# Forward pass of a hybrid attention, long-convolution and gated-MLP network

A Trainium2 kernel in Tile, and a series of changes to it. Each change is traced through the code, then its result is given.

The model runs two layers that combine a long convolution, differential attention and gated branches, and then a second stage with attention and FFN blocks. Most matrix products are split into high and low parts and summed by three matmuls each into PSUM banks; ACT and DVE evacuate and split, POOL supplies powers, and SP and POOL start the DMAs. Side work (`hyena_filter`, `spectra`, `heads`, `cond_cols`, the `rest()` of `make_h`) is written as generators in the queue `bg`, and the projections step through it by `tick`. Tiles come from tagged pools with fixed slot counts, such as three for `pm`, four for `w2` and `st`, and one for `po`. Tile orders accesses to a tile and makes a new tile wait until the readers of the slot's earlier tile are done.

## The inputs

The reference program's inputs, by name, type and shape:

~~~text
x: float32 [1, 256, 1024]
c: float32 [1, 1024]
ctx: float32 [1, 256, 1024]
c_ctx: float32 [1024]
ada_w: float32 [2, 1024, 3072]
ada_b: float32 [2, 3072]
norm_pre: float32 [2, 1024]
norm_post: float32 [2, 1024]
w_in: float32 [2, 1024, 8704]
da_lambda: float32 [2, 4, 64]
da_subln: float32 [2, 128]
hy_short_w: float32 [2, 3, 1536]
hy_short_b: float32 [2, 1536]
hy_f_w1: float32 [2, 33, 64]
hy_f_b1: float32 [2, 64]
hy_f_w2: float32 [2, 64, 64]
hy_f_b2: float32 [2, 64]
hy_f_w3: float32 [2, 64, 1024]
hy_f_freq: float32 [2, 2, 64]
hy_bias: float32 [2, 512]
gm_ln_g: float32 [2, 512]
gm_ln_b: float32 [2, 512]
gm_ws: float32 [2, 8, 128, 128]
gm_bs: float32 [2, 8, 128]
w_branch: float32 [2, 3, 512, 1024]
w_out: float32 [2, 1024, 1024]
ffn1_norm_2: float32 [2, 1024]
ffn1_w_gate_2: float32 [2, 1024, 2816]
ffn1_w_up_2: float32 [2, 1024, 2816]
ffn1_w_down_2: float32 [2, 2816, 1024]
mix_norm_2: float32 [2, 1024]
ffn2_norm_2: float32 [2, 1024]
ffn2_w_gate_2: float32 [2, 1024, 2816]
ffn2_w_up_2: float32 [2, 1024, 2816]
ffn2_w_down_2: float32 [2, 2816, 1024]
a_w_qkv_2: float32 [1, 1024, 3072]
a_w_o_2: float32 [1, 1024, 1024]
kv_norm_2: float32 [1024]
kv_w_2: float32 [1024, 2048]
b_w_q_2: float32 [1, 1024, 1024]
b_w_o_2: float32 [1, 1024, 1024]
final_norm_2: float32 [1024]
~~~

## The kernel

This version passes the check below. Parts that the changes do not touch are left out, as marked.

~~~python
import math
from contextlib import ExitStack, nullcontext
import numpy as np
import concourse.bass as bass
import concourse.tile as tile
from concourse import mybir
from concourse.masks import make_identity
from concourse._compat import with_exitstack
F32 = mybir.dt.float32
F32R = mybir.dt.float32r
BF16 = mybir.dt.bfloat16
AF = mybir.ActivationFunctionType
OP = mybir.AluOpType
AX = mybir.AxisListType
EPS = 1e-6
CK, CV, CQ, CGA, CHY, CGB, CGM, CGC, CMG = 0, 512, 1024, 1536, 2048, 3584, 4096, 5120, 5632
DFF = 2816
GAP = 2600.0
GAP2 = 1000.0
LAM_INIT = [0.8 - 0.6 * math.exp(-0.3 * l) for l in range(2)]
def r32(ap):
    return ap.bitcast(F32)
@with_exitstack
def model(ctx: ExitStack, tc: tile.TileContext, I, COL, out, dump=None):
    nc = tc.nc
    PE, ACT, DVE, POOL, SP = nc.tensor, nc.scalar, nc.vector, nc.gpsimd, nc.sync
    dump = dump or (lambda name, ap: None)
    keep = ctx.enter_context(tc.tile_pool(name="keep", bufs=1))
    wp = ctx.enter_context(tc.tile_pool(name="weights", bufs=1))
    psA = ctx.enter_context(tc.tile_pool(name="psA", bufs=4, space=bass.MemoryType.PSUM))
    psB = ctx.enter_context(tc.tile_pool(name="psB", bufs=1, space=bass.MemoryType.PSUM))
    def bank(shape=(128, 512), tag="aux"):
        return psB.tile(list(shape), F32, name=tag, tag=tag, bufs=2 if tag == "aux" else 1)
    def mbank():
        return psA.tile([128, 512], F32, name="mm", tag="mm")
# ... lines 36 to 41 left out
    def tick(ns):
        owed[0] = max(owed[0] - ns, 0.0) if bg else 0.0
        if bg and owed[0] == 0.0:
            step()
    def drain():
        while bg:
            step()
        owed[0] = 0.0
    ident = keep.tile([128, 128], F32, name="ident")
    make_identity(nc, ident)
    cols = keep.tile([128, I["cols"].shape[1]], F32, name="cols")
    SP.dma_start(cols, I["cols"])
    def col(name, l=None, n=None):
        o, w = COL[name if l is None else f"{name}{l}"]
        return cols[:, o:o + w] if n is None else cols[:, o + n:o + n + 1]
    mhalf = keep.tile([128, 8], F32, name="mhalf")
    POOL.memset(mhalf, -0.5)
    def xtile(shape=(128, 2, 1024), dt=F32):
        return keep.tile(list(shape), dt, name="xs", tag="xs")
    pool = ctx.enter_context(tc.tile_pool(name="work", bufs=1))
    def w2(shape=(128, 512)):
        return pool.tile(list(shape), F32, name="w2", tag="w2", bufs=4)
    def pm(shape=(128, 512)):
        return pool.tile(list(shape), F32, name="pm", tag="pm", bufs=3)
    def sqd(shape=(128, 256)):
        return pool.tile(list(shape), F32, name="sqd", tag="sqd", bufs=2)
    def small(w=1, tag="small"):
        return pool.tile([128, w], F32, name=tag, tag=tag, bufs=8)
    def slot(tag, shape, dt=F32):
        return pool.tile(shape, dt, name=tag, tag=tag, bufs=1)
    def st(shape, dt=F32R):
        return pool.tile(shape, dt, name="st", tag="st", bufs=4)
    last_split = [None, None]
    def split(hi, lo, src):
        last_split[:] = ACT.activation(hi, src, AF.Copy), DVE.tensor_tensor(lo, src, r32(hi), op=OP.subtract)
    rawalloc, hlalloc, early = [], [], []
    def rawload(W, k0, kbn, c0, n):
        raw = rawalloc.pop(0) if rawalloc else wp.tile([128, 4, 512], F32, name="raw", tag="raw", bufs=2)
        SP.dma_start(raw[:, :kbn, :n],
                     W[k0 * 128:(k0 + kbn) * 128, c0:c0 + n].rearrange("(k p) n -> p k n", p=128))
        return raw
    def wload(W, k0, kbn, c0, n):
        raw = rawload(W, k0, kbn, c0, n)
        got = []
        for s in range(0, kbn, 2):
# ... lines 87 to 89 left out
            else:
                hi = wp.tile([128, 2, 512], F32R, name="hi", tag="hi", bufs=4)
                lo = wp.tile([128, 2, 512], F32R, name="lo", tag="lo", bufs=4)
# ... lines 93 to 97 left out
    def mm3(o, xh, xl, hi, lo, start, stop):
        PE.matmul(o, lhsT=xh, rhs=hi, start=start, stop=False)
        PE.matmul(o, lhsT=xh, rhs=lo, start=False, stop=False)
        last_mm[0] = PE.matmul(o, lhsT=xl, rhs=hi, start=False, stop=stop)
    def lin(W, KB, c0, n, xs_, evac, tmajor=0, last=None, ready=lambda t: None):
        ps = [mbank() for _ in xs_]
        halves = []
# ... lines 105 to 132 left out
    def linT(W, KB, c0, nb, movs, T, evac, mid=None):
        per = 512 // T
        ps = [mbank() for _ in range((nb + per - 1) // per)]
        for k0 in range(0, KB, 4):
# ... lines 137 to 141 left out
            for which in [[p] for p in parts] if k0 == 0 and mid else [parts]:
                if k0 == 0 and mid and which[0] is parts[1]:
                    after = mid[0]()
                for half in halves:
                    for b in range(nb):
                        o = (b % per) * T
                        for kb, hi, lo in half:
                            wh, wl = hi[:, b * 128:(b + 1) * 128], lo[:, b * 128:(b + 1) * 128]
                            with after() if callable(after) else nullcontext():
                                for m, w, x in which:
                                    xh, xl = x(kb)
                                    p_ = ps[b // per][:, o + m:o + m + w]
                                    if len(xh.shape) == 3:
                                        p_ = p_.rearrange("p (u t) -> p u t", t=xh.shape[2])
                                    mm3_T(p_, wh, wl, xh, xl, kb == 0 and m == 0 and b % per == 0,
                                          kb == KB - 1 and m + w == T and (b % per == per - 1 or b == nb - 1), True)
                        tick(len(half) * T * 1.27 * len(which) / len(parts))
        for i, p in enumerate(ps):
# ... lines 160 to 166 left out
    def linM(W, c0, x, evac):
        raw = rawalloc.pop(0) if rawalloc else wp.tile([128, 4, 512], F32, name="raw", tag="raw", bufs=2)
        SP.dma_start(raw.rearrange("p a (b n) -> p (a b) n", n=256), W[:, c0:c0 + 256].rearrange("(k p) n -> p k n", p=128))
        ps = [mbank().rearrange("p (u t) -> p u t", t=256) for _ in range(2)]
        for s in (0, 1):
            hi = wp.tile([128, 2, 512], F32R, name="hi", tag="hi", bufs=4)
            lo = wp.tile([128, 2, 512], F32R, name="lo", tag="lo", bufs=4)
# ... lines 174 to 186 left out
    def joined(d, ps):
        ACT.activation(d, ps[:, 1, :], AF.Copy)
        DVE.tensor_tensor(d, d, ps[:, 0, :], op=OP.add)
    def transpose4(src, tag="tr"):
        ps = bank(tag=tag)
        for i, s in enumerate(src):
            PE.transpose(ps[:, i * 128:(i + 1) * 128], s, ident)
        return ps[:, :len(src) * 128].rearrange("p (a b) -> p a b", b=128)
    powers = []
    def rsqrt(a, b, eps, tag="rstd"):
        r = pool.tile([128, 1], F32, name=tag, tag=tag, bufs=8 if tag == "rstdb" else 6)
        if b is None:
            DVE.tensor_scalar(r, a, eps, None, op0=OP.add)
        else:
            DVE.scalar_tensor_tensor(r, a, eps, b, op0=OP.add, op1=OP.add)
        powers.append(POOL.tensor_tensor(r, r, mhalf[:, :1], op=OP.pow))
        return r
    def norm_rstd(src, xn):
        s2 = small(2)
        for q in range(2):
            ACT.activation(xn[q], src[:, q * 512:(q + 1) * 512], AF.Square, scale=1.0 / 32, accum_out=s2[:, q:q + 1])
        return rsqrt(s2[:, 0:1], s2[:, 1:2], EPS, "rstdb")
    def halves_of(h):
        return h if isinstance(h, tuple) else (h[:, 0], h[:, 1])
    def unit_tok(h, t):
        hi, lo = halves_of(h)
        return lambda kb: (hi[:, kb, t * 128:(t + 1) * 128], lo[:, kb, t * 128:(t + 1) * 128])
    def unit_T(h):
        return lambda kb: (h[:, 0, kb, :], h[:, 1, kb, :])
# ... lines 216 to 219 left out
    H = keep.tile([128, 2, 2, 8, 256], F32R, name="H")
    def second_half(*shape):
        n = math.prod(shape)
        names = "abcd"[:len(shape)]
        return H[:, 1].rearrange("p a k t -> p (a k t)")[:, :n].rearrange(
            f"p ({' '.join(names)}) -> p {' '.join(names)}", **dict(zip(names, shape)))
    def first():
        xin = I["x"][0].rearrange("(j p) d -> p j d", p=128)
        cin = I["ctx"][0].rearrange("(j p) d -> p j d", p=128)
        xs = xtile()
        SP.dma_start(xs, xin)
        crow = pool.tile([128, 2, 1024], F32, name="crow")
        ones = pool.tile([128, 128], F32, name="ones")
        POOL.memset(ones, 1.0)
        cfull = pool.tile([128, 8, 32], F32, name="cfull")
# ... lines 235 to 244 left out
        def ada(l, js, mod, full=False):
            for j in js:
                ps = mbank() if full is False else bank()
                for k0 in (0, 4):
                    if full is not False:
                        raw = full.pop(0) if isinstance(full, list) else rawload(I["ada_w"][l], k0, 4, j * 512, 512)
                        quad = [(k0 + i, raw[:, i, :]) for i in range(4)]
                    else:
                        quad = []
                        for i, tag in enumerate(("hi", "lo")):
                            raw = wp.tile([128, 2, 512], F32, name=tag, tag=tag, bufs=4)
                            kk = k0 + 2 * i
                            SP.dma_start(raw, I["ada_w"][l][kk * 128:(kk + 2) * 128, j * 512:(j + 1) * 512]
                                         .rearrange("(k p) n -> p k n", p=128))
                            quad += [(kk, raw[:, 0, :]), (kk + 1, raw[:, 1, :])]
# ... lines 260 to 274 left out
                    DVE.tensor_tensor(d, pc, bias, op=OP.add)
                    if j >= 2:
                        g = col("norm_pre", l)[:, (j % 2) * 4:(j % 2) * 4 + 4]
                        DVE.scalar_tensor_tensor(d, d, 1.0, g.unsqueeze(2).to_broadcast([128, 4, 2]),
                                                 op0=OP.add, op1=OP.mult)
        def cond_rows():
            cf = crow.rearrange("p u k -> p (u k)")
            for i in range(4):
                c = cf[:, i * 512:(i + 1) * 512]
                t = w2()
                ACT.activation(t, c, AF.Tanh, scale=0.5)
                DVE.scalar_tensor_tensor(c, t, 1.0, c, op0=OP.add, op1=OP.mult)
        def cond_cols(jobs, place):
            blocks = [(job, b) for job in jobs for b in range(4)]
            loaded = []
            for i in range(len(blocks) + 2):
                if i < len(blocks):
                    (l, n, nu, d), b = blocks[i]
                    wt = place()
                    SP.dma_start(wt, I["ada_t"][l][(n + b) * 128:(n + b + 1) * 128, :])
                    loaded.append(wt)
                if i >= 2:
                    (l, n, nu, d), b = blocks[i - 2]
                    wt = loaded.pop(0)
                    for u in range(nu):
                        junk = pool.tile([128, 1024], BF16, name="w2", tag="w2", bufs=4)
                        DVE.tensor_tensor_reduce(junk, wt, crow[:, u, :], scale=0.5, scalar=0.0, op0=OP.mult, op1=OP.add,
                                                 accum_out=d[:, b, u:u + 1])
                    if b == 3:
                        bias = col("ada_b", l)[:, n:n + 4].unsqueeze(2).to_broadcast([128, 4, nu])
                        DVE.tensor_tensor(d[:, :, :nu], d[:, :, :nu], bias, op=OP.add)
                        if 8 <= n < 16:
                            g = col("norm_pre", l)[:, n - 8:n - 4]
                            DVE.scalar_tensor_tensor(d, d, 1.0, g.unsqueeze(2).to_broadcast([128, 4, 2]), op0=OP.add, op1=OP.mult)
                    yield 2200.0 * nu
                else:
                    yield GAP
        def gate_cols(mod):
            return mod[:, 2].rearrange("p (j b) u -> p j b u", j=2)
        def ada_gate(l, cols_, gt):
            npb = []
            for j in range(2):
                npb.append(w2())
                SP.dma_start(npb[j], I["norm_post"][l:l + 1, j * 512:(j + 1) * 512].partition_broadcast(128))
            yield 2 * GAP
            for j in range(2):
                for u in range(gt.shape[1]):
                    ps = transpose4([cols_[:, j, b, u:u + 1].to_broadcast([128, 128]) for b in range(4)])
                    DVE.tensor_tensor(gt[:, u, j * 512:(j + 1) * 512], ps.rearrange("p a b -> p (a b)"), npb[j], op=OP.mult)
                    yield GAP
        def reduced_sin(a, n, ps, b, f):
            DVE.tensor_scalar(a, ps, b, f, op0=OP.add, op1=OP.mult)
            M = 12582912.0
            DVE.tensor_scalar(n, a, 0.15915494309189535, M, op0=OP.mult, op1=OP.add)
            DVE.tensor_scalar(n, n, -M, None, op0=OP.add)
            for c_ in (6.28125, 0.0019350051879882812, 3.019916050561733e-07):
                DVE.scalar_tensor_tensor(a, n, -c_, a, op0=OP.mult, op1=OP.add)
            DVE.tensor_scalar(a, a, 3.1415925, -3.1415925, op0=OP.min, op1=OP.max)
            ACT.activation(a, a, AF.Sin)
        def hyena_filter(l, ready=None):
            after = nullcontext if l else lambda: tc.issue_after(last_mm[0].ins)
            gap = (GAP, GAP / 2)[l]
            if l == 0:
                yield 5 * gap
            wk = slot(("s1", "s8")[l], [128, 4, 512])
            zt, w1, w2_ = wk[:33, 2, 0:256], wk[:33, 1, 0:64], wk[:64, 1, 64:128]
            SP.dma_start(zt, I["zt"])
            SP.dma_start(w1, I["hy_f_w1"][l])
            SP.dma_start(w2_, I["hy_f_w2"][l])
            w3 = st([128, 2, 512], F32)
            SP.dma_start(w3[:64], I["hy_f_w3"][l].rearrange("k (c n) -> k c n", c=2))
            room = st([128, 2, 512], F32)
            win = [w2(), w2()]
            for tb in range(2):
                SP.dma_start(win[tb], I["win"][:, tb, :])
            yield 3 * gap
            hid, hid2 = wk[:64, 0, 0:256], wk[:64, 3, 0:256]
            for i, (w, x, a) in enumerate(((w1, zt, hid), (w2_, hid, hid2))):
                ps = bank()
                with after():
                    PE.matmul(ps[0:64, 0:256], lhsT=w, rhs=x, start=True, stop=True)
                reduced_sin(a, wk[:64, 3 * i, 256:512], ps[0:64, 0:256], col(f"hy_f_b{i + 1}_", l)[0:64],
                            col(f"hy_f_freq{i}_", l)[0:64])
                yield 3 * gap
            while ready is not None and not ready:
                yield GAP
            A = [pool.tile([128, 2, 512], F32R, name=n, tag=n) for n in ("wh", "wl")]
            B = [st([128, 2, 512]), st([128, 2, 512])]
            fs = [wk[:, 2, :], room[:, 0, :]]
            for tb in range(2):
                h = [(wk[:, 0, :], room[:, 1, :])[tb], wk[:, 1, :]]
                for c in range(2):
                    ps = bank()
                    with after():
                        PE.matmul(ps, lhsT=hid2[:, tb * 128:(tb + 1) * 128], rhs=w3[:64, c, :], start=True, stop=True)
                    DVE.tensor_tensor(h[c], ps, win[tb], op=OP.mult)
                    yield gap
                if tb == 0:
                    DVE.memset(h[1][0:1, :], 0.0)
                for D, op, f in ((A, OP.add, fs[0]), (B, OP.subtract, fs[1])):
                    DVE.tensor_tensor(f, h[0], h[1], op=op)
                    split(D[0][:, tb, :], D[1][:, tb, :], f)
                for hc in h:
                    ACT.activation(hc, hc, AF.Square)
                DVE.tensor_tensor(h[0], h[0], h[1], op=OP.add)
            yield 2 * gap
            pk = bank((128, 4, 2), "po")
            with after():
                for tb, h2 in enumerate((wk[:, 0, :], room[:, 1, :])):
                    for b in range(4):
                        PE.matmul(pk[:, b, :], lhsT=h2[:, b * 128:(b + 1) * 128], rhs=ones[:, 0:2],
                                  start=tb == 0 and b == 0, stop=tb == 1 and b == 3, skip_group_check=True)
            rk = pool.tile([128, 4], F32, name="rk", tag="rk")
            kk = small(4)
            DVE.tensor_copy(kk.unsqueeze(2), pk[:, :, 0:1])
            POOL.tensor_tensor(rk, kk, mhalf[:, :4], op=OP.pow)
            yield 2 * gap
            Fh, Fl = st([128, 2, 512]), st([128, 2, 512])
            with after():
                POOL.dma_start(Fh, I["Fh"])
                POOL.dma_start(Fl, I["Fl"])
            yield 2 * gap
            Ksp = slot(("s2", "s1")[l], [128, 4, 512])
            K256 = pool.tile([128, 512], F32, name="K256", tag="K256")
            for i in range(4):
                D = A if i < 2 else B
                ps = bank()
                c = slice(i * 128, (i + 1) * 128)
                with after():
                    for tb in range(2):
                        mm3(ps, Fh[:, tb, c], Fl[:, tb, c], D[0][:, tb, :], D[1][:, tb, :], tb == 0, tb == 1)
                ACT.activation(Ksp[:, i, :], ps, AF.Copy)
                yield gap
            ps = bank()
            for tb in range(2):
                for hl in range(2):
                    PE.matmul(ps[0:1, :], lhsT=Fh[:, tb, 256:257], rhs=A[hl][:, tb, :],
                              start=tb == 0 and hl == 0, stop=tb == 1 and hl == 1)
            DVE.tensor_copy(K256, Ksp[:, 0, :])
            DVE.tensor_copy(K256[0:1, :], ps[0:1, :])
            DVE.memset(Ksp[0:1, 2, :], 0.0)
            D, G = st([128, 2, 512]), st([128, 2, 4, 128])
            POOL.dma_start(D, I["D"])
            POOL.dma_start(G, I["G"])
            spec[:] = [D, G, Ksp, K256, rk]
            yield gap
        def normT(src):
            xn = [pm(), pm()]
            r = norm_rstd(src, xn)
            for q in range(2):
                DVE.tensor_scalar(xn[q], src[:, q * 512:(q + 1) * 512], r, None, op0=OP.mult)
                yield q, transpose4([xn[q][:, i * 128:(i + 1) * 128] for i in range(4)], ("tr", "po")[q])
        def modulate(xh, mod, u, h, k0):
            for k in range(k0, k0 + 4, 2):
                f = w2((128, 2, 256))
                for i in range(2):
                    if i:
                        ACT.activation(f[:, i, :], xh[:, k + i, :], AF.Identity, scale=mod[:, 1, k + i, u:u + 1],
                                       bias=mod[:, 0, k + i, u:u + 1])
                    else:
                        DVE.tensor_scalar(f[:, i, :], xh[:, k + i, :], mod[:, 1, k + i, u:u + 1],
                                          mod[:, 0, k + i, u:u + 1], op0=OP.mult, op1=OP.add)
                split(h[:, 0, k:k + 2, :], h[:, 1, k:k + 2, :], f)
        rests = []
        def make_h(src, j, mod, u, h):
            xn = [pm(), pm()]
            r = norm_rstd(src, xn)
            for q in range(2):
                DVE.tensor_scalar(xn[q], src[:, q * 512:(q + 1) * 512], r, None, op0=OP.mult)
            def rest():
                yield (5000, 1000, 6000, 4000)[2 * u + j]
                for q in range(2):
                    with tc.high_priority():
                        with tc.issue_after(last_mm[0].ins):
                            ps = transpose4([xn[q][:, i * 128:(i + 1) * 128] for i in range(4)], ("tr", "po")[q])
                        f = w2((128, 4, 128))
                        for i in range(4):
                            kb = 4 * q + i
                            if i % 2:
                                ACT.activation(f[:, i, :], ps[:, i, :], AF.Identity, scale=mod[:, 1, kb, u:u + 1],
                                               bias=mod[:, 0, kb, u:u + 1])
                            else:
                                DVE.tensor_scalar(f[:, i, :], ps[:, i, :], mod[:, 1, kb, u:u + 1],
                                                  mod[:, 0, kb, u:u + 1], op0=OP.mult, op1=OP.add)
                        split(*unit_dst(h, j, q), f)
                    if q: yield 0
            rests.append(rest())
            bg.append(rests[-1])
        def made(n):
            while any(r in bg for r in rests[:n]):
                step()
        def silu2(ps):
# ... lines 467 to 473 left out
        def layer(l, hs, last, hooks, mid=None, beside=None):
            W = I["w_in"][l]
            nu = 1 if last else 2
            T = 256 * nu
# ... lines 478 to 480 left out
            def zT(c0, evac, mid=None):
                linT(W, 8, c0, 4, movs, T, evac, mid)
# ... lines 483 to 497 left out
                def f(b0, m, ps):
                    for i in range(m):
                        conv(blk + b0 + i, ps[:, i, :], dst[:, b0 + i, :])
# ... lines 501 to 508 left out
            def spectra():
# ... lines 510 to 519 left out
                for u, eo in enumerate(eos):
                    for i in range(2):
                        ps = transpose4([eo[:, i, b, :] for b in range(4)])
                        ps = ps.rearrange("p a b -> p (a b)")
                        split(uT[:, u, 0, i, :], uT[:, u, 1, i, :], ps)
                        yield GAP
                    Yh = slot("s2", [128, 4, 512], F32R) if last else xtile((128, 4, 512), F32R)
                    Yl = [pool.tile([128, 2, 512], F32R, name=n, tag=n) for n in ("wh", "wl")]
                    for p in range(2):
                        U = []
# ... lines 530 to 537 left out
                        for o, (a, b_, op) in ((p, (kr, ki, OP.subtract)), (2 + p, (ki, kr2, OP.add))):
                            y, z = w2(), w2()
                            DVE.tensor_tensor(y, U[0], a, op=OP.mult)
                            DVE.tensor_tensor(z, U[1], b_, op=OP.mult)
                            DVE.tensor_tensor(y, y, z, op=op)
                            split(Yh[:, o, :], Yl[o // 2][:, o % 2, :], y)
                        yield (3, 5)[p] * GAP
                    ends = []
                    for fs in ((0, 3), (1, 2)):
# ... lines 547 to 549 left out
                        ends.append(ps)
                    y, front, back = w2(), w2(), w2()
                    ACT.activation(y, ends[0], AF.Copy)
                    DVE.tensor_tensor(front, y, ends[1], op=OP.add)
                    DVE.tensor_tensor(back, y, ends[1], op=OP.subtract)
                    yield 3 * GAP
                    for b0 in (0, 2):
                        ps = transpose4([e[:, b * 128:(b + 1) * 128] for b in (b0, b0 + 1) for e in (front, back)],
                                        ("tr", "po")[b0 // 2])
                        for b in (b0, b0 + 1):
                            us_ = u_[:, b, u * 256:(u + 1) * 256]
                            DVE.tensor_scalar(us_, us_, col("hy_bias", l, b), None, op0=OP.mult)
                            for i, d in enumerate((us_[:, 0:128], us_[:, 128:256][:, ::-1])):
                                DVE.scalar_tensor_tensor(d, ps[:, 2 * (b - b0) + i, :], rk[:, b:b + 1], d,
                                                         op0=OP.mult, op1=OP.add)
                        yield 2 * GAP
            conv_ = spectra()
            bg.append(conv_)
            if l == 0:
                SP.dma_start(rope, I["rope"])
                SP.dma_start(crow, I["crow"].partition_broadcast(128))
            lp = w2((128, 4, 64))
            SP.dma_start(lp, I["da_lambda"][l:l + 1].partition_broadcast(128))
            lpp = lp.rearrange("p (a b) d -> p a b d", b=2)
            lr = w2((128, 2, 64))
            DVE.tensor_tensor(lr, lpp[:, :, 0, :], lpp[:, :, 1, :], op=OP.mult)
            ls = small(2)
# ... lines 577 to 579 left out
            nlam = pool.tile([128, 1], F32, name="nlam", tag="nlam")
            DVE.scalar_tensor_tensor(nlam, le[:, 1:2], -LAM_INIT[l], le[:, 0:1], op0=OP.add, op1=OP.subtract)
            sub = pool.tile([128, 1], F32, name="sub", tag="sub")
# ... lines 583 to 586 left out
            def qk_evac(dst):
                def f(t, ps):
# ... lines 589 to 593 left out
                    p3 = ps.rearrange("p (h d) -> p h d", d=64)
                    y = w2((128, 8, 64))
                    DVE.tensor_tensor(y, p3, sn, op=OP.mult)
                    DVE.tensor_tensor(dst[:, t, :].rearrange("p (h d) -> p h d", d=64), p3, cs, op=OP.mult)
# ... lines 598 to 607 left out
            def heads():
                on.append(slot("s1", [128, 4, T]) if last else xtile((128, 4, T)))
                gap = GAP
                units = [(h, t) for h in range(4) for t in range(2 * nu)]
                stacks = {}
                def stack(h):
                    hc = slice(h * 128, (h + 1) * 128)
                    kst = st([128, 2, 512])
                    qa, qb = st([128, 2, 512]), st([128, 2, 512])
                    for d, src, n, by in ((kst, k_, 512, 1.0), (qa, q_, T, 0.125)):
                        p_ = transpose4([src[:, t, hc] for t in range(n // 128)]).rearrange("p a b -> p (a b)")
                        for m, (a, b_) in enumerate(((slice(0, 64), slice(64, 128)), (slice(64, 128), slice(0, 64)))):
                            ACT.activation(d[a, m, :n], p_[a, :], AF.Copy, scale=by)
                            DVE.scalar_tensor_tensor(d[b_, m, :n], p_[a, :], by, r32(d[a, m, :n]),
                                                     op0=OP.mult, op1=OP.subtract)
                        yield gap
                    ACT.activation(qb[0:64, :, :T], r32(qa[64:128, :, :T]), AF.Copy)
                    DVE.tensor_copy(qb[64:128, :, :T], r32(qa[0:64, :, :T]))
                    stacks[h] = kst, qa, qb
# ... lines 627 to 661 left out
                    DVE.tensor_scalar(ms, ms, 1.0 / 128, EPS, op0=OP.mult, op1=OP.add)
                    POOL.tensor_tensor(ms, ms, mhalf[:, 0:1], op=OP.pow)
                    DVE.tensor_scalar(o, po, ms, None, op0=OP.mult)
                    return h, t, o
                def out(h, t, o):
                    ACT.activation(on[0][:, h, t * 128:(t + 1) * 128], transpose4([o])[:, 0, :], AF.Copy, scale=sub)
                yield from stack(0)
                s = w = o = None
                for n in range(len(units) + 2):
                    s2 = s
                    s = None
                    if n < len(units):
                        s = scores(*units[n])
                        yield gap
                    if s2:
                        w = weights(*s2)
                        yield gap
                    if o:
                        out(*o)
                        o = None
                    if w:
                        o = values(*w)
                        w = None
                        yield gap
                    if n + 1 < len(units) and units[n + 1][0] != units[n][0]:
                        yield from stack(units[n + 1][0])
            heads_ = heads()
            bg.append(heads_)
            if beside:
                bg.append(beside())
            if not last:
                x0 = slot("s1", [128, 4, T])
            zT(CHY, conv_to(0, x0))
            def gb_evac(b0, m, ps):
                x = x0[:, b0:b0 + m, :]
                DVE.tensor_tensor(x, x, silu2(ps), op=OP.mult)
            zT(CGB, gb_evac)
            while conv_ in bg:
                step()
            for b in range(4):
# ... lines 702 to 704 left out
            nt = 2 * nu
            vt = slot("s2", [128, 4, 512])
            vn = vt[:, :nt, :]
            if last:
# ... lines 709 to 712 left out
            lng, lnb = lnt[:, 0, :], lnt[:, 1, :]
            SP.dma_start(lng, I["gm_ln_g"][l:l + 1].partition_broadcast(128))
            SP.dma_start(lnb, I["gm_ln_b"][l:l + 1].partition_broadcast(128))
            wsT = wst.rearrange("p a (g q) -> p (a g) q", q=128)
# ... lines 717 to 733 left out
            def gu_evac(b0, m, ps):
                ACT.activation(uu[:, b0:b0 + m, :], ps, AF.Gelu)
# ... lines 736 to 757 left out
                    def mg_evac(b0, m, ps):
                        ACT.activation(sg[:, b0:b0 + m, :], ps, AF.Tanh, scale=0.5)
# ... lines 760 to 800 left out
            def ga_evac(b0, m, ps):
                o = on[0][:, b0:b0 + m, :]
                DVE.tensor_tensor(o, o, silu2(ps), op=OP.mult)
# ... lines 804 to 810 left out
        def tail(l, hm, gt, res, done):
            nu = len(hm)
            toks = [unit_tok(h, t) for h in hm for t in range(2)]
            ssq = [small(2) for _ in toks]
            y = slot("s45", [128, len(toks), 1024])
            def ev(n):
                def f(t, ps):
                    u, j = divmod(t, 2)
                    c = slice(n * 512, (n + 1) * 512)
                    ACT.activation(y[:, t, c], ps, AF.Square, scale=1.0 / 32, accum_out=ssq[t][:, n:n + 1])
                    DVE.tensor_tensor(y[:, t, c], ps, gt[:, u, c], op=OP.mult)
                    if n == 1:
                        r = rsqrt(ssq[t][:, 0:1], ssq[t][:, 1:2], 16 * EPS)
                        for c in (slice(0, 512), slice(512, 1024)):
                            DVE.scalar_tensor_tensor(res[u][:, j, c], y[:, t, c], r, res[u][:, j, c], op0=OP.mult, op1=OP.add)
                        done(u, j)
                return f
            room, room2 = slot("mg", [128, 4, 2, 512], F32R), slot("s0", [128, 2, 2, 512], F32R)
            more = [(room[:, 0], room[:, 1]), (room[:, 2], room[:, 3]), (room2[:, 0], room2[:, 1]),
                    tuple(slot(t, [128, 2, 512], F32R) for t in ("wh", "wl"))]
            W = I["w_out"][l]
            if nu == 2:
                for n in range(2):
                    lin(W, 8, n * 512, 512, toks, ev(n), tmajor=4 * n, last=more if n else None)
                return
            ps = [[mbank() for _ in toks] for _ in range(2)]
            def go(t, n, halves):
                for half in halves:
                    for kb, hi, lo in half:
                        mm3(ps[n][t], *toks[t](kb), hi, lo, kb == 0, kb == 7)
                    tick(1300)
            parts = [(n, wload(W, k0, 4, n * 512, 512)) for k0, n in ((0, 0), (0, 1))]
            hlalloc.extend(more)
            parts += [(n, wload(W, k0, 4, n * 512, 512)) for k0, n in ((4, 0), (4, 1))]
            for t in range(2):
                for i, (n, halves) in enumerate(parts):
                    go(t, n, halves)
                    if i > 1:
                        with tc.high_priority():
                            ev(n)(t, ps[n][t])
        def newmod():
            return pool.tile([128, 4, 8, 2], F32, name="mod", tag="mod", bufs=2)
        cs = slot("s45", [128, 2, 1024])
        xh = [slot("s7", [128, 8, 256]), slot("s8", [128, 8, 256])]
        mod0, mod1 = newmod(), newmod()
        big = slot("mg", [128, 2, 4, 512])
        rawalloc.append(slot("s1", [128, 4, 512]))
        held = [slot("s0", [128, 4, 512]), slot("s2", [128, 4, 512]), big[:, 0], big[:, 1]]
        hs = [H[:, 0], H[:, 1]]
        def norm0(u, s):
            for j in range(2):
                for q, ps in normT(s[:, j, :]):
                    ACT.activation(xh[u][:, 4 * q:4 * q + 4, j * 128:(j + 1) * 128], ps, AF.Copy)
# ... lines 864 to 866 left out
        early.append(wload(I["w_in"][0], 0, 4, CHY + 512, 512))
        SP.dma_start(cs, cin)
        with tc.issue_after(last_split[0].ins):
            modulate(xh[0], mod0, 0, hs[0], 0)
        norm0(1, cs)
        modulate(xh[1], mod0, 1, hs[1], 0)
        bg.append(hyena_filter(0))
        def mid0():
            rawalloc.extend(held)
            raws = [rawload(I["ada_w"][0], k0, 4, j * 512, 512) for j in (1, 3) for k0 in (0, 4)]
            with tc.high_priority():
                ada(0, (1, 3), mod0, raws)
            return lambda: tc.issue_after(last_ada[0].ins)
        def mid1():
            for u in range(2):
                modulate(xh[u], mod0, u, hs[u], 4)
        mid = mid0, mid1, [(u * 256, 256, unit_T(h)) for u, h in enumerate(hs)]
        rope = pool.tile([128, 2, 2, 64], F32, name="rope", tag="rope")
        gt = []
        def beside0():
            cond_rows()
            yield GAP
            jobs = [(1, 4 * j, 2, mod1[:, j // 2, (j % 2) * 4:(j % 2) * 4 + 4, :]) for j in range(4)]
            jobs += [(0, 16 + 4 * j, 2, gcols[0][:, j]) for j in range(2)]
            yield from cond_cols(jobs, lambda: st([128, 1024], F32))
        gcols = [gate_cols(mod0)]
        def gt0():
            gt.append(slot("s2", [128, 2, 1024]))
            bg.append(ada_gate(0, gcols[0], gt[0]))
        hooks = [lambda: None] * 4 + [gt0]
        hm = layer(0, hs, False, hooks, mid, beside0)
        xs = xtile()
        SP.dma_start(xs, xin)
        res = [xs, slot("s7", [128, 2, 1024])]
        SP.dma_start(res[1], cin)
        def done0(u, j):
            make_h(res[u][:, j, :], j, mod1, u, hs[u])
        tail(0, hm, gt[0], res, done0)
        bg.append(hyena_filter(1))
        made(2)
        dump("xs0", xs)
        gt.clear()
        room = slot("mg", [128, 4, 1024])
        places = iter([room[:, i % 4, :] for i in range(8)])
        gcols[0] = gate_cols(mod1)
        bg.append(cond_cols([(1, 16 + 4 * j, 1, gcols[0][:, j]) for j in range(2)], lambda: next(places)))
        def gt1():
            gt.append(slot("s2", [128, 1, 1024]))
            bg.append(ada_gate(1, gcols[0], gt[0]))
        hm = layer(1, hs, True, [lambda: None] * 4 + [gt1])
        g1 = slot("s8", [128, 1024])
        SP.dma_start(g1, I["ffn1_norm_2"][0:1].partition_broadcast(128))
        then = norm_to_h(xs, g1)
        tail(1, hm, gt[0], [xs], lambda u, j: then(j))
# ... lines 921 to 923 left out
    def scaled(x, g, j, r):
        xn = [w2(), w2()]
        for q in range(2):
            c = slice(q * 512, (q + 1) * 512)
            DVE.scalar_tensor_tensor(xn[q], x[:, j, c], r, g[:, c], op0=OP.mult, op1=OP.mult)
        return xn
    def normed(x, g, j):
        with tc.high_priority():
            rs[j] = norm_rstd(x[:, j], [w2(), w2()])
            return scaled(x, g, j, rs[j])
    def turned(xn, h, j):
# ... lines 935 to 938 left out
    def norm_to_h(x, g):
        def f(j):
# ... lines 941 to 946 left out
            pending[j] = rest()
            bg.append(pending[j])
        return f
    def ready(j):
        while pending.get(j) in bg:
            step()
    def second(xs):
        rot = pool.tile([128, 2, 2, 16], F32, name="rot", tag="rope")
# ... lines 955 to 968 left out
            def g0_evac(t, ps):
                sg[t] = w2()
                ACT.activation(sg[t], ps, AF.Silu)
# ... lines 972 to 1016 left out
        def attention(hkv, hq, Wk, ck, Wv, cv, Wq, cq, mask, Wo, then):
            tq = [unit_tok(hq, t) for t in range(2)]
            tkv = tq if hkv is hq else [unit_tok(hkv, t) for t in range(2)]
            mk = slot("K256", [128, 2, 256])
            SP.dma_start(mk, I["masks"][:, mask])
            ho = slot("mg", [128, 2, 8, 256], F32R)
            k, q, v = {}, {}, {}
            def proj(W, c0, toks, d, scale, rotate, tmajor):
                def f(t, ps):
                    ACT.activation(d[:, t, :], ps, AF.Copy, scale=scale)
                    if rotate:
                        rotary(d[:, t, :], t, 8)
                lin(W, 8, c0, 512, toks, f, tmajor, ready=ready if toks is tq else lambda t: None)
                return d
            stacks = {}
            def stack(s, d, g):
                ps = transpose4([s[:, t, (2 * g + i) * 128:(2 * g + i + 1) * 128] for i in range(2) for t in range(2)])
                ps = ps.rearrange("p (i t) b -> p i (t b)", t=2)
                for m, (a, b_) in enumerate(((slice(0, 64), slice(64, 128)), (slice(64, 128), slice(0, 64)))):
                    ACT.activation(d[a, :, m, :], ps[a], AF.Copy)
                    DVE.tensor_tensor(d[b_, :, m, :], ps[a], r32(d[a, :, m, :]), op=OP.subtract)
            def kstacks(hf):
                for g in range(2):
                    room = second_half(12, 256) if g else slot("s45", [128, 12, 256], F32R)
                    stacks[hf, g] = [room[:, 4 * i:4 * i + 4, :].rearrange("p (i m) t -> p i m t", m=2) for i in range(3)]
                    stack(k[hf], stacks[hf, g][0], g)
                    yield GAP2
            def heads(hf):
                for g in range(2):
                    _, qa, qb = stacks[hf, g]
                    stack(q[hf], qa, g)
                    ACT.activation(qb[0:64], r32(qa[64:128]), AF.Copy)
                    DVE.tensor_copy(qb[64:128], r32(qa[0:64]))
                    yield GAP2
                pT = pTs[hf] = [short[:, hf], slot(("s1", "s0")[hf], [128, 4, 4, 128])]
                def scores(t, g, i):
                    nk = 128 * (t + 1)
                    kst, qa, qb = stacks[hf, g]
                    qs = slice(t * 128, (t + 1) * 128)
                    ps = bank((128, 2, 256))
                    for m in range(2):
                        PE.matmul(ps[:, m, :], lhsT=qa[:, i, m, qs], rhs=kst[:, i, m, :], start=True, stop=False)
                        PE.matmul(ps[:, m, :], lhsT=qb[:, i, m, qs], rhs=kst[:, i, m, :], start=False, stop=True)
                    s = pm((128, 2, 256))[:, :, :nk]
                    DVE.tensor_tensor(s, ps[:, :, :nk], mk[:, t, None, :nk].to_broadcast([128, 2, nk]), op=OP.add)
                    nm = small(2)
                    DVE.tensor_reduce(nm, s, axis=AX.X, op=OP.max, negate=True)
                    l = small(2)
                    for m in range(2):
                        ACT.activation(s[:, m, :], s[:, m, :], AF.Exp, bias=nm[:, m:m + 1], accum_out=l[:, m:m + 1])
                    DVE.reciprocal(l, l)
                    for m in range(2):
                        DVE.tensor_scalar(s[:, m, :], s[:, m, :], l[:, m:m + 1], None, op0=OP.mult)
                    return s
                def weights(t, g, i, s):
                    pt = transpose4([s[:, m, b * 128:(b + 1) * 128] for m in range(2) for b in range(t + 1)])
                    ACT.activation(pT[t][:, 2 * g + i, :2 * (t + 1), :], pt, AF.Copy)
                begun = []
                for u in [(t, g, i) for t in range(2) for g in range(2) for i in range(2)] + [None] * 2:
                    if len(begun) == 2 or not u:
                        weights(*begun.pop(0))
                    if u:
                        begun.append((*u, scores(*u)))
                    yield GAP2
            def values(hf):
                pT = pTs[hf]
# ... lines 1083 to 1103 left out
            def out(t, c, parts):
                for half in parts[c]:
                    for kb, hi, lo in half:
                        xh, xl = toks[t](kb)
                        mm3(po[2 * t + c], xh, xl, hi, lo, kb == 0, kb == 7)
                    tick(1300)
# ... lines 1110 to 1131 left out
        def FFN(w, l, then, beside=None):
            ffn(I[f"ffn{w}_w_gate_2"][l], I[f"ffn{w}_w_up_2"][l], I[f"ffn{w}_w_down_2"][l], beside, then)
        def to_norm(row):
            return lambda: norm_to_h(xs, gain(row))
# ... lines 1136 to 1138 left out
        W = I["a_w_qkv_2"][0]
# ... lines 1140 to 1150 left out
        W = I["kv_w_2"]
# ... lines 1152 to 1173 left out
def _pair(x):
    x = np.asarray(x, np.float64).astype(np.float32)
    hi = _round12(x)
    return hi, (x - hi).astype(np.float32)
def _consts():
# ... lines 1179 to 1189 left out
    C, S = np.cos(th), -np.sin(th)
    S[:, 0] = np.where(t % 2, -1.0, 1.0)
    F = np.concatenate([C[:, 0::2], C[:, 1::2], S[:, 0::2], S[:, 1::2]], 1)
    c["Fh"], c["Fl"] = [a.reshape(2, 128, 512).transpose(1, 0, 2) for a in _pair(F)]
    th = np.pi * ((2 * t[:128, None] + 1) * f[None, :] % 1024) / 512.0
    C, S = np.cos(th), -np.sin(th)
    S[:, 0] = np.where(t[:128] % 2, 1.0, -1.0)
    D = np.concatenate([C[:, 0::2], C[:, 1::2], S[:, 0::2], S[:, 1::2]], 1)
# ... lines 1198 to 1248 left out
_INS = ["x", "ctx", "ada_w", "norm_post", "w_in", "da_lambda", "hy_f_w1", "hy_f_w2", "hy_f_w3",
# ... lines 1250 to 1260 left out
def kernel(**inputs):
# ... lines 1262 to 1265 left out
    I = {n: nc.dram_tensor(f"in_{n}", a.shape, F32, kind="ExternalInput").ap() for n, a in arrays.items()}
    out = nc.dram_tensor("out_0", (1, 256, 1024), F32, kind="ExternalOutput").ap()
# ... lines 1268 to 1272 left out
~~~

## The check

Each version is built for the chip and then run in the instruction-level simulator with its race detector on. The run must end, and the outputs must be finite and agree with the reference within bounds. A version can fail by a data race (a PSUM bank conflict among them), a semaphore race, a deadlock, NaN or inf, wrong values, a read of memory that it has not written, or a refusal by the build. The simulator fills memory that was never written with NaN and refuses most reads of bytes that still belong to an earlier tile. Tile gives a tile its slot at its first write; tiles of one tag take their slots in the order in which the code first writes them, while other ready work may be reordered; a deadlock over slots is found when the kernel is built.

## Change 1, to the kernel above

~~~diff
--- before.py
+++ after.py
@@ -358,6 +358,10 @@
                 yield 3 * gap
             while ready is not None and not ready:
                 yield GAP
+            win = [w2(), w2()]
+            for tb in range(2):
+                SP.dma_start(win[tb], I["win"][:, tb, :])
+            yield gap
             A = [pool.tile([128, 2, 512], F32R, name=n, tag=n) for n in ("wh", "wl")]
             B = [st([128, 2, 512]), st([128, 2, 512])]
             fs = [wk[:, 2, :], room[:, 0, :]]
@@ -901,8 +905,10 @@
         SP.dma_start(res[1], cin)
         def done0(u, j):
             make_h(res[u][:, j, :], j, mod1, u, hs[u])
+        ready = []
+        bg.append(hyena_filter(1, ready))
         tail(0, hm, gt[0], res, done0)
-        bg.append(hyena_filter(1))
+        ready.append(0)
         made(2)
         dump("xs0", xs)
         gt.clear()
~~~

The change queues `hyena_filter(1, ready)` before `tail(0, ...)`, holds its second part until `ready` is filled, and loads `win` again after that wait. Two things are to be checked: whether every earlier user of `s8` and of the `st` slots is finished without needing work queued behind the filter, and whether `A` in `wh` and `wl` is first written only after the tail's weights there.

The last printed reader of the earlier `s8` tile, `xh[1]`, is `mid1`, part of layer 0. The layer's `stack` and `beside0`, which use `st`, entered `bg` before the filter. `A` is made behind the `ready` loop, and `ready.append(0)` follows `tail(0, ...)`, so the tail's `wh` and `wl` come first. Both places hold.

What decides is `pm`, with three slots. The filter stands in `bg` ahead of the four `rest()` that `done0` appends. The code thus writes four pairs `xn`, then `pk` and `kk`, then the transposes of `xn`. The q = 0 transposes, into `tr`, free the first tiles of pairs one and two. The slots then hold the second tiles of pairs one and two and pair three's first.

Pair three's second tile waits for pair one's second, whose transposes need `po`. Its one slot holds `pk` until the copy into `kk`. `kk`, tag `small`, is written after pair four's `s2`, which shares its first `ACT.activation` with pair four's `xn[0]`. That tile follows pair three's second: a circle.

Verdict: it deadlocks.

Result: the version deadlocked.

~~~text
DeadlockException: Deadlock detected!
Tile rot_8260 (needed by I-8261, InstDMACopy from kernel.py::961) is waiting for a slot of tag 'rope' of pool 'work' (bufs=1); all of that tag's slots are held by rope_274.
Tile hi_5070 (needed by I-5072, InstActivation from kernel.py::76) is waiting for a slot of tag 'hi' (without tag= or offset=, a tile's tag is its name) of pool 'weights' (bufs=4); all of that tag's slots are held by hi_4932, hi_4936, hi_4990, hi_4994.
Tile raw_5278 (needed by I-5279, InstDMACopy from kernel.py::80) is waiting for a slot of tag 'raw' (without tag= or offset=, a tile's tag is its name) of pool 'weights' (bufs=2); all of that tag's slots are held by raw_5068, raw_5126.
[cut]
~~~

## Change 2, to the kernel above

~~~diff
--- before.py
+++ after.py
@@ -331,12 +331,11 @@
                 DVE.scalar_tensor_tensor(a, n, -c_, a, op0=OP.mult, op1=OP.add)
             DVE.tensor_scalar(a, a, 3.1415925, -3.1415925, op0=OP.min, op1=OP.max)
             ACT.activation(a, a, AF.Sin)
-        def hyena_filter(l, ready=None):
+        def hyena_filter(l):
             after = nullcontext if l else lambda: tc.issue_after(last_mm[0].ins)
-            gap = (GAP, GAP / 2)[l]
             if l == 0:
-                yield 5 * gap
-            wk = slot(("s1", "s8")[l], [128, 4, 512])
+                yield 5 * GAP
+            wk = slot(("s1", "s2")[l], [128, 4, 512])
             zt, w1, w2_ = wk[:33, 2, 0:256], wk[:33, 1, 0:64], wk[:64, 1, 64:128]
             SP.dma_start(zt, I["zt"])
             SP.dma_start(w1, I["hy_f_w1"][l])
@@ -347,7 +346,7 @@
             win = [w2(), w2()]
             for tb in range(2):
                 SP.dma_start(win[tb], I["win"][:, tb, :])
-            yield 3 * gap
+            yield 3 * GAP
             hid, hid2 = wk[:64, 0, 0:256], wk[:64, 3, 0:256]
             for i, (w, x, a) in enumerate(((w1, zt, hid), (w2_, hid, hid2))):
                 ps = bank()
@@ -355,9 +354,7 @@
                     PE.matmul(ps[0:64, 0:256], lhsT=w, rhs=x, start=True, stop=True)
                 reduced_sin(a, wk[:64, 3 * i, 256:512], ps[0:64, 0:256], col(f"hy_f_b{i + 1}_", l)[0:64],
                             col(f"hy_f_freq{i}_", l)[0:64])
-                yield 3 * gap
-            while ready is not None and not ready:
-                yield GAP
+                yield 3 * GAP
             A = [pool.tile([128, 2, 512], F32R, name=n, tag=n) for n in ("wh", "wl")]
             B = [st([128, 2, 512]), st([128, 2, 512])]
             fs = [wk[:, 2, :], room[:, 0, :]]
@@ -368,7 +365,7 @@
                     with after():
                         PE.matmul(ps, lhsT=hid2[:, tb * 128:(tb + 1) * 128], rhs=w3[:64, c, :], start=True, stop=True)
                     DVE.tensor_tensor(h[c], ps, win[tb], op=OP.mult)
-                    yield gap
+                    yield GAP
                 if tb == 0:
                     DVE.memset(h[1][0:1, :], 0.0)
                 for D, op, f in ((A, OP.add, fs[0]), (B, OP.subtract, fs[1])):
@@ -377,7 +374,7 @@
                 for hc in h:
                     ACT.activation(hc, hc, AF.Square)
                 DVE.tensor_tensor(h[0], h[0], h[1], op=OP.add)
-            yield 2 * gap
+            yield 2 * GAP
             pk = bank((128, 4, 2), "po")
             with after():
                 for tb, h2 in enumerate((wk[:, 0, :], room[:, 1, :])):
@@ -388,12 +385,12 @@
             kk = small(4)
             DVE.tensor_copy(kk.unsqueeze(2), pk[:, :, 0:1])
             POOL.tensor_tensor(rk, kk, mhalf[:, :4], op=OP.pow)
-            yield 2 * gap
+            yield 2 * GAP
             Fh, Fl = st([128, 2, 512]), st([128, 2, 512])
             with after():
                 POOL.dma_start(Fh, I["Fh"])
                 POOL.dma_start(Fl, I["Fl"])
-            yield 2 * gap
+            yield 2 * GAP
             Ksp = slot(("s2", "s1")[l], [128, 4, 512])
             K256 = pool.tile([128, 512], F32, name="K256", tag="K256")
             for i in range(4):
@@ -404,7 +401,7 @@
                     for tb in range(2):
                         mm3(ps, Fh[:, tb, c], Fl[:, tb, c], D[0][:, tb, :], D[1][:, tb, :], tb == 0, tb == 1)
                 ACT.activation(Ksp[:, i, :], ps, AF.Copy)
-                yield gap
+                yield GAP
             ps = bank()
             for tb in range(2):
                 for hl in range(2):
@@ -417,7 +414,7 @@
             POOL.dma_start(D, I["D"])
             POOL.dma_start(G, I["G"])
             spec[:] = [D, G, Ksp, K256, rk]
-            yield gap
+            yield GAP
         def normT(src):
             xn = [pm(), pm()]
             r = norm_rstd(src, xn)
@@ -871,6 +868,10 @@
         norm0(1, cs)
         modulate(xh[1], mod0, 1, hs[1], 0)
         bg.append(hyena_filter(0))
+        def later_rows():
+            cond_rows()
+            yield 0.0
+        bg.append(later_rows())
         def mid0():
             rawalloc.extend(held)
             raws = [rawload(I["ada_w"][0], k0, 4, j * 512, 512) for j in (1, 3) for k0 in (0, 4)]
@@ -891,6 +892,8 @@
             yield from cond_cols(jobs, lambda: st([128, 1024], F32))
         gcols = [gate_cols(mod0)]
         def gt0():
+            drain()
+            list(hyena_filter(1))
             gt.append(slot("s2", [128, 2, 1024]))
             bg.append(ada_gate(0, gcols[0], gt[0]))
         hooks = [lambda: None] * 4 + [gt0]
@@ -902,7 +905,6 @@
         def done0(u, j):
             make_h(res[u][:, j, :], j, mod1, u, hs[u])
         tail(0, hm, gt[0], res, done0)
-        bg.append(hyena_filter(1))
         made(2)
         dump("xs0", xs)
         gt.clear()
~~~

The change runs all of `hyena_filter(1)` inside `gt0` after a `drain()`, with `wk` in `s2`, and queues an additional `cond_rows` pass through `later_rows`. Two things are to be checked: whether `crow` is loaded before each `cond_rows` reads it and has had exactly one pass when `cond_cols` uses it, and whether `s1` and `s2` have no reader left when the filter writes them.

`crow` is loaded once, right after `bg.append(conv_)` in layer 0. Two generators now call `cond_rows`: `later_rows`, queued behind `hyena_filter(0)`, and `beside0`, queued after the load. The filter's waits add up to 29 `GAP`, 75.4 µs. One `zT` at `T` = 512 ticks sixteen times 1.3 µs, 20.8 µs, and of the three 512-column blocks from `CHY` to `CGB` the one at `CHY` is projected after the load. So the load precedes both passes.

Each pass works in place: `c` becomes (tanh(c/2) + 1)·c, twice its silu. The second pass takes that as input, and `scale=0.5` in `cond_cols` then gives silu(2·silu(c)). For c = 1 that is 1.19 in place of 0.73.

At the second place, `while conv_ in bg:` has already ended `spectra`, `drain()` ends what is still in `bg` before `list(hyena_filter(1))`, and this hook already gives `s2` to `gt[0]`. The double pass is the break: `mod1` and `gcols[0]` are finite but wrong, and they carry into layer 1's modulation and layer 0's gate.

Verdict: it gives wrong values.

Result: the version gave wrong values.

~~~text
output 0 (1, 256, 1024): relative error 1.107e+00 (under 2e-2 is asked for); farthest at (0, 71, 26): -11.411611557006836 for 4.705360412597656
~~~

## Change 3, to the kernel above

This one passes the check and is taken as given; some later changes start from it.

~~~diff
--- before.py
+++ after.py
@@ -331,12 +331,11 @@
                 DVE.scalar_tensor_tensor(a, n, -c_, a, op0=OP.mult, op1=OP.add)
             DVE.tensor_scalar(a, a, 3.1415925, -3.1415925, op0=OP.min, op1=OP.max)
             ACT.activation(a, a, AF.Sin)
-        def hyena_filter(l, ready=None):
+        def hyena_filter(l):
             after = nullcontext if l else lambda: tc.issue_after(last_mm[0].ins)
-            gap = (GAP, GAP / 2)[l]
             if l == 0:
-                yield 5 * gap
-            wk = slot(("s1", "s8")[l], [128, 4, 512])
+                yield 5 * GAP
+            wk = slot(("s1", "s2")[l], [128, 4, 512])
             zt, w1, w2_ = wk[:33, 2, 0:256], wk[:33, 1, 0:64], wk[:64, 1, 64:128]
             SP.dma_start(zt, I["zt"])
             SP.dma_start(w1, I["hy_f_w1"][l])
@@ -347,7 +346,7 @@
             win = [w2(), w2()]
             for tb in range(2):
                 SP.dma_start(win[tb], I["win"][:, tb, :])
-            yield 3 * gap
+            yield 3 * GAP
             hid, hid2 = wk[:64, 0, 0:256], wk[:64, 3, 0:256]
             for i, (w, x, a) in enumerate(((w1, zt, hid), (w2_, hid, hid2))):
                 ps = bank()
@@ -355,9 +354,7 @@
                     PE.matmul(ps[0:64, 0:256], lhsT=w, rhs=x, start=True, stop=True)
                 reduced_sin(a, wk[:64, 3 * i, 256:512], ps[0:64, 0:256], col(f"hy_f_b{i + 1}_", l)[0:64],
                             col(f"hy_f_freq{i}_", l)[0:64])
-                yield 3 * gap
-            while ready is not None and not ready:
-                yield GAP
+                yield 3 * GAP
             A = [pool.tile([128, 2, 512], F32R, name=n, tag=n) for n in ("wh", "wl")]
             B = [st([128, 2, 512]), st([128, 2, 512])]
             fs = [wk[:, 2, :], room[:, 0, :]]
@@ -368,7 +365,7 @@
                     with after():
                         PE.matmul(ps, lhsT=hid2[:, tb * 128:(tb + 1) * 128], rhs=w3[:64, c, :], start=True, stop=True)
                     DVE.tensor_tensor(h[c], ps, win[tb], op=OP.mult)
-                    yield gap
+                    yield GAP
                 if tb == 0:
                     DVE.memset(h[1][0:1, :], 0.0)
                 for D, op, f in ((A, OP.add, fs[0]), (B, OP.subtract, fs[1])):
@@ -377,7 +374,7 @@
                 for hc in h:
                     ACT.activation(hc, hc, AF.Square)
                 DVE.tensor_tensor(h[0], h[0], h[1], op=OP.add)
-            yield 2 * gap
+            yield 2 * GAP
             pk = bank((128, 4, 2), "po")
             with after():
                 for tb, h2 in enumerate((wk[:, 0, :], room[:, 1, :])):
@@ -388,12 +385,12 @@
             kk = small(4)
             DVE.tensor_copy(kk.unsqueeze(2), pk[:, :, 0:1])
             POOL.tensor_tensor(rk, kk, mhalf[:, :4], op=OP.pow)
-            yield 2 * gap
+            yield 2 * GAP
             Fh, Fl = st([128, 2, 512]), st([128, 2, 512])
             with after():
                 POOL.dma_start(Fh, I["Fh"])
                 POOL.dma_start(Fl, I["Fl"])
-            yield 2 * gap
+            yield 2 * GAP
             Ksp = slot(("s2", "s1")[l], [128, 4, 512])
             K256 = pool.tile([128, 512], F32, name="K256", tag="K256")
             for i in range(4):
@@ -404,7 +401,7 @@
                     for tb in range(2):
                         mm3(ps, Fh[:, tb, c], Fl[:, tb, c], D[0][:, tb, :], D[1][:, tb, :], tb == 0, tb == 1)
                 ACT.activation(Ksp[:, i, :], ps, AF.Copy)
-                yield gap
+                yield GAP
             ps = bank()
             for tb in range(2):
                 for hl in range(2):
@@ -417,7 +414,7 @@
             POOL.dma_start(D, I["D"])
             POOL.dma_start(G, I["G"])
             spec[:] = [D, G, Ksp, K256, rk]
-            yield gap
+            yield GAP
         def normT(src):
             xn = [pm(), pm()]
             r = norm_rstd(src, xn)
@@ -891,6 +888,8 @@
             yield from cond_cols(jobs, lambda: st([128, 1024], F32))
         gcols = [gate_cols(mod0)]
         def gt0():
+            drain()
+            list(hyena_filter(1))
             gt.append(slot("s2", [128, 2, 1024]))
             bg.append(ada_gate(0, gcols[0], gt[0]))
         hooks = [lambda: None] * 4 + [gt0]
@@ -902,7 +901,6 @@
         def done0(u, j):
             make_h(res[u][:, j, :], j, mod1, u, hs[u])
         tail(0, hm, gt[0], res, done0)
-        bg.append(hyena_filter(1))
         made(2)
         dump("xs0", xs)
         gt.clear()
~~~

## Change 4, on top of change 3

~~~diff
--- before.py
+++ after.py
@@ -564,7 +564,6 @@
             bg.append(conv_)
             if l == 0:
                 SP.dma_start(rope, I["rope"])
-                SP.dma_start(crow, I["crow"].partition_broadcast(128))
             lp = w2((128, 4, 64))
             SP.dma_start(lp, I["da_lambda"][l:l + 1].partition_broadcast(128))
             lpp = lp.rearrange("p (a b) d -> p a b d", b=2)
~~~

The change removes the DMA that loads `I["crow"]` into `crow` in layer 0. Two things are to be checked: whether another write fills all of `crow` with those rows before `cond_rows` reads it, and whether `cond_cols` reads rows that have had exactly one `cond_rows` pass.

`crow` is a `[128, 2, 1024]` tile made in `first`, and the diff takes out the DMA that puts the rows of `I["crow"]` into it. What touches it in the printed code is then `cond_rows` and `cond_cols`. `cond_rows` walks the 2048 columns in four slices `c` of 512. For each, `ACT.activation(t, c, AF.Tanh, scale=0.5)` reads `c` before `DVE.scalar_tensor_tensor(c, t, 1.0, c, op0=OP.add, op1=OP.mult)` writes it. The write depends on the read, so it cannot stand in for the load.

The number of passes is as it should be. `beside0` calls `cond_rows()` once and then runs `cond_cols`, whose `DVE.tensor_tensor_reduce(junk, wt, crow[:, u, :], ...)` comes after that pass.

The pass has no rows to work on, though. The Tanh of the first slice is the first access, and it reads memory that was never written, which the check refuses. On a chip, whatever bytes stand there would go into `mod1` and `gcols[0]`, so the harm is real.

Verdict: it reads memory that it has not written, or goes out of bounds.

Result: the version read memory that it had not written, or went out of bounds.

~~~text
RuntimeError: Attempt to read data for sbuf tensor crow_82 (id: 11) accessed memory that's uninitialized
~~~

## Change 5, to the kernel above

~~~diff
--- before.py
+++ after.py
@@ -358,6 +358,10 @@
                 yield 3 * gap
             while ready is not None and not ready:
                 yield GAP
+            win = [w2(), w2()]
+            for tb in range(2):
+                SP.dma_start(win[tb], I["win"][:, tb, :])
+            yield gap
             A = [pool.tile([128, 2, 512], F32R, name=n, tag=n) for n in ("wh", "wl")]
             B = [st([128, 2, 512]), st([128, 2, 512])]
             fs = [wk[:, 2, :], room[:, 0, :]]
@@ -891,6 +895,7 @@
             yield from cond_cols(jobs, lambda: st([128, 1024], F32))
         gcols = [gate_cols(mod0)]
         def gt0():
+            drain()
             gt.append(slot("s2", [128, 2, 1024]))
             bg.append(ada_gate(0, gcols[0], gt[0]))
         hooks = [lambda: None] * 4 + [gt0]
@@ -901,8 +906,10 @@
         SP.dma_start(res[1], cin)
         def done0(u, j):
             make_h(res[u][:, j, :], j, mod1, u, hs[u])
+        ready = []
+        bg.append(hyena_filter(1, ready))
         tail(0, hm, gt[0], res, done0)
-        bg.append(hyena_filter(1))
+        ready.append(0)
         made(2)
         dump("xs0", xs)
         gt.clear()
~~~

The change queues `hyena_filter(1, ready)` before `tail(0, ...)` with its second part held until `ready` is filled, reloads `win` after that wait, and drains `bg` in `gt0`. Two things are to be checked: whether the `s8`, `st` and `w2` tiles the filter writes during the tail find slots whose earlier users are finished, and whether `drain()` in `gt0` can complete every generator then in `bg`.

The filter's first part writes `wk` in `s8`, `w3` in `st` and two `w2` tiles; `room` is made there and first written in the second part. The printed earlier `s8` tile, `xh[1]`, was read for the last time in `mid1`. The first `win` pair is written by DMA and then rebound unread, so its two `w2` slots come back. For `drain()`: it runs inside layer 0, before `ready = []` and before the filter is queued, and `hyena_filter(0)` has `ready` None. The generators in `bg` are bounded loops, so it ends.

The circle lies in the tail's norms. With the filter ahead of the four `rest()` in `bg`, the code writes `pk` and `kk` after four `make_h` calls and before any transpose of their `xn`. `pk` keeps the one `po` slot until it is copied into `kk`. `kk` is a `small` tile and follows the fourth call's `s2`, which is first written together with the fourth `xn[0]`.

That `pm` tile comes after the third call's `xn[1]`. The three `pm` slots then hold `xn[1]` of calls one and two and `xn[0]` of call three. Freeing the first needs a transpose into `po`, which `pk` holds.

Verdict: it deadlocks.

Result: the version deadlocked.

~~~text
DeadlockException: Deadlock detected!
Tile rot_8260 (needed by I-8261, InstDMACopy from kernel.py::962) is waiting for a slot of tag 'rope' of pool 'work' (bufs=1); all of that tag's slots are held by rope_274.
Tile hi_5070 (needed by I-5072, InstActivation from kernel.py::76) is waiting for a slot of tag 'hi' (without tag= or offset=, a tile's tag is its name) of pool 'weights' (bufs=4); all of that tag's slots are held by hi_4932, hi_4936, hi_4990, hi_4994.
Tile raw_5278 (needed by I-5279, InstDMACopy from kernel.py::80) is waiting for a slot of tag 'raw' (without tag= or offset=, a tile's tag is its name) of pool 'weights' (bufs=2); all of that tag's slots are held by raw_5068, raw_5126.
[cut]
~~~

## Change 6, to the kernel above

~~~diff
--- before.py
+++ after.py
@@ -377,7 +377,7 @@
                 for hc in h:
                     ACT.activation(hc, hc, AF.Square)
                 DVE.tensor_tensor(h[0], h[0], h[1], op=OP.add)
-            yield 2 * gap
+            yield 2 * GAP
             pk = bank((128, 4, 2), "po")
             with after():
                 for tb, h2 in enumerate((wk[:, 0, :], room[:, 1, :])):
@@ -388,12 +388,12 @@
             kk = small(4)
             DVE.tensor_copy(kk.unsqueeze(2), pk[:, :, 0:1])
             POOL.tensor_tensor(rk, kk, mhalf[:, :4], op=OP.pow)
-            yield 2 * gap
+            yield 2 * GAP
             Fh, Fl = st([128, 2, 512]), st([128, 2, 512])
             with after():
                 POOL.dma_start(Fh, I["Fh"])
                 POOL.dma_start(Fl, I["Fl"])
-            yield 2 * gap
+            yield 2 * GAP
             Ksp = slot(("s2", "s1")[l], [128, 4, 512])
             K256 = pool.tile([128, 512], F32, name="K256", tag="K256")
             for i in range(4):
~~~

The change makes three waits in `hyena_filter`, around the `pk` sums and the `Fh` and `Fl` loads, use `GAP` instead of `gap`, which doubles them for layer 1. Two things are to be checked: whether `spec` holds layer 1's tiles before `spectra` reads it, and whether the filter's `st` and `po` tiles, first written later among the other work, still get slots without a cycle.

For `l` = 0 `gap` already equals `GAP`, so layer 0 keeps its waits. For `l` = 1 each of the three waits goes from 2600 to 5200 ns. `bg.append(hyena_filter(1))` stands before `layer(1, ...)`, which appends `conv_`; the filter assigns `spec[:]` before its last yield. `spectra` is queued behind it, and `while conv_ in bg:` steps until both are through. A longer wait moves the filter's work among the projections but not past `spectra`, so `spec` holds layer 1's tiles.

`w3`, `room` and the two tiles of `B` fill the four `st` slots. `Fh` and `Fl` take the slots of `w3` and `room`, whose last readers are the `hid2` matmuls and the `pk` matmuls. Those stand earlier in the code and need neither load. `D` and `G` follow the matmuls that read `B`.

In `po`, the transposes of the `rest()` generators come before `pk`, and those of `spectra` after it. `pk` is freed by one copy into `kk`, which needs no later tile. No wait closes on itself.

Verdict: it passes the check.

Result: the version passed the check.

## Change 7, on top of change 3

~~~diff
--- before.py
+++ after.py
@@ -194,7 +194,7 @@
         return ps[:, :len(src) * 128].rearrange("p (a b) -> p a b", b=128)
     powers = []
     def rsqrt(a, b, eps, tag="rstd"):
-        r = pool.tile([128, 1], F32, name=tag, tag=tag, bufs=8 if tag == "rstdb" else 6)
+        r = pool.tile([128, 1], F32, name=tag, tag=tag, bufs=6)
         if b is None:
             DVE.tensor_scalar(r, a, eps, None, op0=OP.add)
         else:
@@ -278,6 +278,7 @@
                         DVE.scalar_tensor_tensor(d, d, 1.0, g.unsqueeze(2).to_broadcast([128, 4, 2]),
                                                  op0=OP.add, op1=OP.mult)
         def cond_rows():
+            SP.dma_start(crow, I["crow"].partition_broadcast(128))
             cf = crow.rearrange("p u k -> p (u k)")
             for i in range(4):
                 c = cf[:, i * 512:(i + 1) * 512]
~~~

The change lowers the `rstdb` tag from eight buffers to six and makes `cond_rows` load `crow` itself, beside the load already in layer 0. Two things are to be checked: whether six `rstdb` slots cover every tile still to be read when the next is written, and whether the second load of `crow` is ordered after the first and before the `cond_rows` arithmetic.

`norm_rstd` takes one `rstdb` tile per call. In `normT`, which `norm0` runs to its end, and in `make_h`, its two readers, `DVE.tensor_scalar(xn[q], ..., r, None, op0=OP.mult)`, are written in the same call, and `rest()` reads `xn` instead. In `normed` the tile is kept as `rs[j]`, for `j` 0 and 1, so later lines can name two at most, and `scaled` reads it straight away. The readers in `normT` and `make_h` write in place into `xn` and need no new slot; those in `scaled` first write `w2` tiles that come before the next call's, so none needs a later `rstdb` tile. A slot therefore comes back whatever is queued behind it, and six are enough.

The first load of `crow` stands in layer 0 ahead of `bg.append(beside())`. The second runs when `beside0` enters `cond_rows`, ahead of the four slices. Both are started by SP, and the Trainium skill's page "DMA: Bandwidth & Descriptors" says that one queue does not order two DMAs. Tile does: it tracks the write after write on the tile and the read after write for `ACT.activation(t, c, AF.Tanh, scale=0.5)`.

Both loads bring the same rows into all 2 × 1024 columns. One in-place pass follows, and `cond_cols` reads after it, so its values are unchanged.

Verdict: it passes the check.

Result: the version passed the check.

## Change 8, to the kernel above

~~~diff
--- before.py
+++ after.py
@@ -347,7 +347,7 @@
             win = [w2(), w2()]
             for tb in range(2):
                 SP.dma_start(win[tb], I["win"][:, tb, :])
-            yield 3 * gap
+            yield 3 * GAP
             hid, hid2 = wk[:64, 0, 0:256], wk[:64, 3, 0:256]
             for i, (w, x, a) in enumerate(((w1, zt, hid), (w2_, hid, hid2))):
                 ps = bank()
@@ -355,9 +355,7 @@
                     PE.matmul(ps[0:64, 0:256], lhsT=w, rhs=x, start=True, stop=True)
                 reduced_sin(a, wk[:64, 3 * i, 256:512], ps[0:64, 0:256], col(f"hy_f_b{i + 1}_", l)[0:64],
                             col(f"hy_f_freq{i}_", l)[0:64])
-                yield 3 * gap
-            while ready is not None and not ready:
-                yield GAP
+                yield 3 * GAP
             A = [pool.tile([128, 2, 512], F32R, name=n, tag=n) for n in ("wh", "wl")]
             B = [st([128, 2, 512]), st([128, 2, 512])]
             fs = [wk[:, 2, :], room[:, 0, :]]
@@ -368,7 +366,7 @@
                     with after():
                         PE.matmul(ps, lhsT=hid2[:, tb * 128:(tb + 1) * 128], rhs=w3[:64, c, :], start=True, stop=True)
                     DVE.tensor_tensor(h[c], ps, win[tb], op=OP.mult)
-                    yield gap
+                    yield GAP
                 if tb == 0:
                     DVE.memset(h[1][0:1, :], 0.0)
                 for D, op, f in ((A, OP.add, fs[0]), (B, OP.subtract, fs[1])):
~~~

The change doubles layer 1's waits in the first part of `hyena_filter` by using `GAP`, and removes the loop that waits on `ready`. Two things are to be checked: whether `w2` tiles of other work can get slots while `win` holds two of the four across the longer waits, and whether `A` and `B` still find `wh`, `wl` and `st` free without the `ready` loop.

For `l` = 0 `gap` equals `GAP` already; layer 1's waits go from 3900 to 7800 ns and from 1300 to 2600 ns. `win` holds two of four `w2` slots until `DVE.tensor_tensor(h[c], ps, win[tb], op=OP.mult)`. Between its loads and those reads the filter works in `wk`, `room`, `wh`, `wl`, `st` and PSUM banks and writes no further `w2` tile, so freeing `win` needs no `w2` slot. `spectra`, with `y`, `front` and `back`, and `cond_cols` are queued behind the filter. The layer's own `w2` tiles, such as `lp`, `lr` and the `y` of `qk_evac`, have the two slots left, and the reads of `win` wait for none of them. Nothing can wait in a circle.

`ready` defaults to None, and the calls `hyena_filter(0)` and `hyena_filter(1)` pass nothing, so the removed loop never yielded. The tail writes and reads its `wh` and `wl` tiles before `bg.append(hyena_filter(1))`, so `A` comes after them. `w3` and `room` take two `st` slots and `B` the other two; layer 0's `stack` and `beside0` tiles stand earlier in `bg`. `A` and `B` find their slots as the code orders them.

Verdict: it passes the check.

Result: the version passed the check.
